# A change to a kernel

A Trainium2 kernel in raw Bass. Each change is traced through the code before it is run; then its result is given, and at the end why.

## The inputs

From the reference program:

~~~python
D_MODEL = 1024
BATCH = 1
SEQ = 256
DEPTH = 1
MEM_LEN = 256
MEM_HEADS = 4
MEM_HEAD_DIM = D_MODEL // MEM_HEADS
A_HEADS = 8
A_HEAD_DIM = 64
A_WIDTH = A_HEADS * A_HEAD_DIM
MOBA_BLOCK = 256
MOBA_TOPK = 3
B_HEADS = 4
B_QK_DIM = 64
B_V_DIM = 2 * B_QK_DIM
B_QK_WIDTH = B_HEADS * 2 * B_QK_DIM
B_WIDTH = B_HEADS * B_V_DIM
MIX_WIDTH = A_WIDTH + B_WIDTH
IN_WIDTH = 3 * A_WIDTH + 2 * B_QK_WIDTH + B_WIDTH
IN_SPLITS = [A_WIDTH, 2 * A_WIDTH, 3 * A_WIDTH, 3 * A_WIDTH + B_QK_WIDTH, 3 * A_WIDTH + 2 * B_QK_WIDTH]
N_ATT_HEADS = A_HEADS + B_HEADS
REL_BUCKETS = 32
REL_MAX_DIST = 128
D_FF = -(-8 * D_MODEL // (3 * 256)) * 256
Q_BLOCK = 128
EPS = 1e-6
NEG_INF = -1e30
DEPTH_2 = 2
N_A = DEPTH_2 // 2
N_B = DEPTH_2 - N_A
N_MEM = 256
HEAD_DIM = 64
RWKV_HEADS = 12
RWKV_DIM = RWKV_HEADS * HEAD_DIM
MEM_DIM = MEM_HEADS * HEAD_DIM
MIX_WIDTH_2 = RWKV_DIM + MEM_DIM
DECAY_LORA = 64
AAA_LORA = 64
MV_LORA = 32
GATE_LORA = 128
A_IN = RWKV_IN + MEM_DIM
MLA_HEADS = 12
def setup_inputs(seed=0):
    out = dict(first_inputs(seed))
    for name, value in second_inputs(seed + 1).items():
        if name != "x":
            out[name + "_2"] = value
    return out
def setup_inputs(seed=0):
    import zlib
    import numpy as np
    out = dict(_drawn_inputs(seed))
    spreads = {}
    factors = {'moba_out_g': 3.377,
     'diff_subln_g': 3.821,
     'cross_norm_g': 8.0,
     'mem_norm_g': 8.0,
     'ffn_norm_g': 3.448,
     'mem_norm_g_2': 8.0,
     'a_norm1_g_2': 2.951,
     'a_aaa_bias_2': 3.092,
     'a_lnx_g_2': 6.161,
     'a_lnx_b_2': 4.619,
     'a_norm2_g_2': 3.496,
     'kv_norm_g_2': 8.0,
     'kv_latent_g_2': 8.0,
     'b_norm1_g_2': 8.0,
     'b_q_norm_g_2': 8.0,
     'b_norm2_g_2': 4.796,
     'final_norm_g_2': 2.857}
    for name, (base, spread) in spreads.items():
        noise = np.random.default_rng([zlib.crc32(name.encode()), seed]).standard_normal(out[name].shape)
        drawn = base * np.exp(spread * noise) if base else spread * noise
        out[name] = __import__('jax').numpy.asarray(drawn.astype(out[name].dtype))
    for name, factor in factors.items():
        out[name] = (out[name] * factor).astype(out[name].dtype)
    return out
~~~

## The kernel

This version passes the check below. Parts that the changes do not touch are left out, as marked.

~~~python
import math
import numpy as np
import concourse.bass as bass
from concourse import mybir
F32 = mybir.dt.float32
F32R = mybir.dt.float32r
I32 = mybir.dt.int32
ACT = mybir.ActivationFunctionType
ALU = mybir.AluOpType
AX = mybir.AxisListType
P = 128
S = 256
# ... lines 13 to 27 left out
C = 64
NC = S // C
LEVELS = 5
SHB = 20
# ... lines 32 to 35 left out
class Signal:
    def __init__(self, nc, name, step=1, **stages):
        self.sem, self.step = nc.alloc_semaphore(name), step
        self.first, self.count, at = {}, stages, 0
        for stage, n in stages.items():
            self.first[stage] = at
            at += n
    def at(self, stage, n):
        assert 0 <= n < self.count[stage], (stage, n)
        return self.sem, self.step * (self.first[stage] + n + 1)
    def all(self, stage):
        return self.at(stage, self.count[stage] - 1)
# ... lines 48 to 50 left out
    def at(self, chain, n):
        return self.chains[chain].at("all", n)
    def all(self, chain):
        return self.chains[chain].all("all")
    def of(self, chain):
        return self.chains[chain].sem
class Steps:
    def __init__(self, nc, engine, name):
        self.engine, self.sem, self.n = engine, nc.alloc_semaphore(name), 0
    def mark(self, instruction):
        instruction.then_inc(self.sem, 1)
        self.n += 1
        return self.n
    def so_far(self):
        return self.sem, self.n
JOBS = {}
# ... lines 67 to 80 left out
AIN_PAIRS = (((18, 19), (20, 21)), ((6, 7), (8, 9)), ((10, 11), (12, 13)), ((0, 1), (2, 3)), ((4, 5),), ((14, 15), (16, 17)))
# ... lines 82 to 125 left out
SHIFTED = [b for pairs in AIN_PAIRS for pair in pairs for b in pair if b < SHB]
# ... lines 127 to 139 left out
class Kernel:
# ... lines 141 to 146 left out
    def signals(self):
        nc = self.nc
        att = ATTENTIONS
        heads = {n: a[0] * a[1] for n, a in att.items()}
# ... lines 151 to 217 left out
        self.qk = Signal(nc, "logits_made", **heads)
        self.biased = Signal(nc, "logits_biased", **{n: heads[n] for n, a in att.items() if a[2]})
        self.maxed = Signal(nc, "logits_maxed", **heads)
        self.exped = Signal(nc, "exps", **heads)
        self.inverse = Signal(nc, "inverse_sums", **iters)
        self.e_turned = Signal(nc, "exps_turned", **iters)
        self.pt = Signal(nc, "weights_t", **iters)
        self.pv = Signal(nc, "values_weighed", **iters)
        self.o = Signal(nc, "heads_out", **iters)
        self.rw_signals()
    def rw_signals(self):
        nc = self.nc
        self.bias_made = Signal(nc, "bias_lines", heads=NH)
        self.line_v = Signal(nc, "bias_lines_by_dve", heads=NH // 2)
        self.line_a = Signal(nc, "bias_lines_by_act", heads=NH // 2)
        self.pe_once = Signal(nc, "pe_products", mixcols=1, cols=1, up=12, squares=1, gate=3, norms=3, rk=3)
# ... lines 234 to 247 stand in the diff
        self.xt_v = ChainSignal(nc, "inverse_ts_added", both)
        self.x_v = ChainSignal(nc, "inverses_turned", both)
        self.kb_p = Signal(nc, "key_rows_turned", chunk=2 * (NC - 1))
        self.kb_a = Signal(nc, "key_rows_kept", chunk=2 * (NC - 1))
        self.rhs_p = ChainSignal(nc, "rhs_made", NC)
        self.rhs_a = ChainSignal(nc, "rhs_kept", NC)
        self.av_p = Signal(nc, "rhs_of_values_made", chunk=2 * (NC - 1))
        self.u_p = ChainSignal(nc, "u_made", NC)
        self.u_a = ChainSignal(nc, "u_kept", NC)
        self.st_p = Signal(nc, "states_made", chunk=NC - 1)
        self.st_v = Signal(nc, "states_kept", chunk=NC - 1)
        self.y_p = Signal(nc, "y_made", chunk=NC)
        self.sq_a = Signal(nc, "y_squares", chunk=NC)
        self.var_p = Signal(nc, "y_variances", chunk=NC)
        self.ln_a = Signal(nc, "y_logs", chunk=NC)
        self.rs_a = Signal(nc, "y_inverse_deviations", chunk=NC)
        self.t_v = Signal(nc, "y_gated", chunk=NC)
        self.o_v = Signal(nc, "y_out", chunk=NC + 1)
        self.o_hi = Signal(nc, "y_out_hi", chunk=NC + 1)
        self.o_lo = Signal(nc, "y_out_lo", chunk=NC + 1)
# ... lines 268 to 276 left out
    def memory(self):
# ... lines 278 to 284 left out
        at = nc.sbuf_base + (-nc.sbuf_base) % 64
# ... lines 286 to 301 left out
        self.masks = self.sb("chunk_masks", [P, 8, C], mybir.dt.bfloat16)
        self.head_of = self.sb("head_of", [P, RWB, RW_HEADS])
        self.same_head, self.centring = self.sb("same_head", [P, P]), self.sb("centring", [P, P])
        self.lnx_eps, self.unit = self.sb("lnx_eps", [P, 1]), self.sb("unit", [P, C])
        self.omk, self.omm = self.sb("one_less_k_a", [P, RWB]), self.sb("one_less_mu", [P, SHB])
        self.middle = self.sb("middle_of_decays", [P, 2])
        self.state_factor = self.sb("state_factor", [P, RWB, NC - 1])
# ... lines 309 to 350 left out
        self.raw = [g[:, 0:2 * S].rearrange("p (k t) -> p k t", k=2) for g in self.gains]
        self.sh, self.qmT = work("shifted", 48, [P, SHB, S]), work("memory_queries", 94, [P, 2, S])
# ... lines 353 to 357 left out
        self.fac, self.rk = work("key_factor", 30, [P, RWB, S]), in_channels("r_k", 6.125, [P, RWB, S])
        self.ar, self.bk = work("a_and_r", 24, [P, RWB, NC, 2 * C]), work("b_and_k", 36, [P, RWB, NC, 2 * C])
        self.gate = self.xn[:, :, 0:RW].rearrange("p t (j s) -> p j t s", s=S)
        self.gated, self.rest = in_channels("gate_and_gain", 6.125, [P, RWB, S]), in_channels("y_rest", 0, [P, RWB, S])
        self.vu = work("v_and_u", 84.5, [P, NC, RW])
        self.g_places = [(h, n, work(f"chunk_products_{h}", kb, [P, n, NC, 2 * C])) for h, n, kb in ((0, 6, 68), (6, 3, 14), (9, 3, 48))]
        self.g = [g[:, i, :, :] for _, n, g in self.g_places for i in range(n)]
        self.kb = [work("key_rows_0", 54, [P, RW]), work("key_rows_1", 57, [P, RW]), in_channels("key_rows_2", 12.25, [P, RW])]
        self.xt = work("inverse_t", 8, [P, NT, RW_HEADS, C])
# ... lines 367 to 407 left out
    def rstd_cols(self, stage):
        if stage in ROW_NORMS:
            return self.row_rstd[:, ROW_NORMS.index(stage), :]
        return self.ch_rstd[:, CH_NORMS.index(stage), 0:2]
# ... lines 412 to 444 left out
        at, w = {"a": (0, 64), "b": (512, P), "c": (0, 256), "l": (0, 64)}.get(tag, (RW, 64))
# ... lines 446 to 464 left out
    def col(self, name, b):
        return self.cols[:, COL_OF[name] + b:COL_OF[name] + b + 1]
Y_BANK, VARIANCE_BANK = (7, 7, 7, 6), (7, 7, 2, 3)
ROW_NORMS = ("mix", "mem", "moba", "mem2", "lat", "qlat")
CH_NORMS = ("cross", "ffn0", "n1", "ffn1", "kvb", "ffn2", "last")
COL_OF, ROWS_LOADED = {}, 0
for _n, _w in (("a_shift_mu_2", SHB * P), ("a_decay_bias_2", RW), ("a_aaa_bias_2", RW), ("a_k_k_2", RW), ("a_k_a_2", RW),
               ("a_r_k_2", RW), ("a_lnx_g_2", RW), ("a_lnx_b_2", RW)):
    COL_OF[_n] = ROWS_LOADED
    ROWS_LOADED += _w // P
def recurrence_order():
    order = []
    for level in range(1, LEVELS + 1):
# ... lines 478 to 487 stand in the diff
    for level in range(1, LEVELS + 1):
        order += [("first", 2, level), ("first", 3, level)] + [(piece, n, 0) for piece, n in beside.pop(0)]
        order += [("second", 2, level), ("second", 3, level)] + [(piece, n, 0) for piece, n in beside.pop(0)]
    order += [(piece, n, 0) for piece, n in (
        ("u", 2), ("memory", 0), ("low", 9), ("state", 2), ("scale", 0), ("low", 10), ("values", 3), ("rhs", 3), ("low", 11), ("before", 2),
        ("scale", 1), ("u", 3), ("low", 12), ("low", 13), ("y", 2), ("before", 3), ("low", 14), ("low", 15), ("y", 3), ("variance", 2), ("way", 0), ("variance", 3), ("way", 1), ("scale", 2), ("scale", 3))]
    return order
def key_side(c):
    return slice(C * (c % 2), C * (c % 2) + C)
def removal_side(c):
    return key_side(c + 1)
def out_parts(c):
    return [(c, 0, RWB)] if c < NC - 1 else [(c, 4, RWB), (c + 1, 0, 4)]
def tensor_program(k):
    nc, PE, bank, ident = k.nc, k.nc.tensor, k.bank, k.ident[:, :]
# ... lines 503 to 508 left out
        for sem, value in after:
# ... lines 510 to 517 left out
    def turned_ready(stage, tok, kk, low):
        n = next(n for n, g in enumerate(TURNS[stage]) if g[0] == tok and g[1] <= kk < g[1] + g[2])
        if (stage, n, low) not in known:
            known.add((stage, n, low))
            PE.wait_ge(*(k.ch_lo if low else k.ch_hi).at(stage, n))
    def split_ready(stage, part, kk, low):
        if (stage, part, kk, low) not in known:
            known.add((stage, part, kk, low))
            PE.wait_ge(*(k.x_lo if low else k.x_hi).at(stage, KT * part + kk))
    PASSES = ((0, k.w_hi), (0, k.w_lo), (1, k.w_hi))
    def product(name, i, x, turned=None, split=None):
        u, k0, n = k.of[name][i]
        _, _, _, _, _, width, pitch = k.units[u]
        banks, first, final = JOBS[name][4], i == 0, i == len(k.of[name]) - 1
        s, segs = u % RING, [(c, min(512, width - c)) for c in range(0, width, 512)]
        PE.wait_ge(k.lo_done, u + 1)
        for tok in range(NT):
            for p_, (low, w) in enumerate(PASSES):
                for kk in range(n):
# ... lines 537 to 540 left out
                    for c, cw in segs:
                        m = matmul(bank[banks[tok * len(segs) + c // 512]][:, 0:cw], x[low][:, k0 + kk, tok * P:(tok + 1) * P],
                                   w[:, s, kk * pitch + c:kk * pitch + c + cw], first and p_ == 0 and kk == 0,
# ... lines 544 to 547 left out
    def first_product(x):
        banks = JOBS["in0"][4]
        PE.wait_ge(k.hi_done, 1)
        for p_, (low, w) in enumerate(((0, k.w_hi), (1, k.w_hi), (0, k.w_lo))):
# ... lines 552 to 574 left out
    def channel_product(name, i, x, turned=None, split=None, between=None):
        u, k0, n = k.of[name][i]
        _, _, _, _, _, width, pitch = k.units[u]
        first, final, tiles = i == 0, i == len(k.of[name]) - 1, width // P
# ... lines 579 to 613 left out
    def kept(name):
# ... lines 615 to 678 left out
    X, M, L, Q = (k.XH, k.XL), (k.MH, k.ML), (k.LH, k.LL), (k.QH, k.QL)
# ... lines 680 to 682 left out
    nc.tensor.transpose(bank[3][:, 0:KT], k.gain_rows[0:KT, :], k.ident[0:KT, 0:KT]).then_inc(k.pe_once.sem, 1)
# ... lines 684 to 688 left out
    for h in range(NH):
# ... lines 690 to 695 left out
        if h >= 6:
            PE.wait_ge(*(k.line_a if h % 2 else k.line_v).at("heads", (h - 6) // 2))
        matmul(b[:, 0:RL], k.tab_hi[:, h:h + 1].to_broadcast((NB, P)), k.hot_r[:, :], True, False)
        matmul(b[:, 0:RL], k.tab_lo[:, h:h + 1].to_broadcast((NB, P)), k.hot_r[:, :], False, True).then_inc(k.bias_made.sem, 1)
    PE.wait_ge(*k.line_v.at("heads", 3))
    PE.wait_ge(*k.line_a.at("heads", 3))
# ... lines 702 to 705 left out
    PE.wait_ge(*k.line_v.all("heads"))
    PE.wait_ge(*k.line_a.all("heads"))
# ... lines 708 to 713 left out
    unit = one_unit(beside, {n: X if n[0] == "i" else M for n in beside}, "in2", {"ck0": "mem"})
    def beside_a(i):
        if i == 4:
# ... lines 717 to 721 left out
            nc.tensor.transpose(bank[3][:, P:P + n], k.gain_rows[0:n, :], k.ident[0:n, 0:n]).then_inc(k.pe_once.sem, 1)
# ... lines 723 to 762 left out
    unit = one_unit(["kv_m0", "kv_m1"], {"kv_m0": M, "kv_m1": M}, "cq0", {"kv_m0": "mem2"})
# ... lines 764 to 865 left out
    for g in range(2):
        name = f"aout{g}"
        way_part(name, 0, range(4), (0, 1), False, ready=None if g else NC - 1).then_inc(k.used, 1)
        way_part(name, 1, range(4), (0, 1, 2, 3), False, True, None if g else NC).then_inc(k.used, 1)
# ... lines 870 to 944 left out
def recurrence_tensor(k, matmul, heads_turned, attention, way_part, projection):
    nc, PE, bank, ident = k.nc, k.nc.tensor, k.bank, k.ident[:, :]
    sh, ar, bk = k.sh, k.ar, k.bk
    def decays(m_):
        for b in range(2 * m_, 2 * m_ + 2) if m_ < 3 else ():
# ... lines 950 to 955 left out
            matmul(bank[4 + b % 2][:, 0:S], k.decay_up[0:64, b * P:(b + 1) * P], sh[0:64, 18, :], True,
                   True).then_inc(k.pe_once.sem, 1)
    def rates(m_):
        for b in range(2 * m_, 2 * m_ + 2) if m_ < 3 else ():
            if b == 0:
                PE.wait_ge(*k.shifted.at("sh", SHIFTED.index(18)))
            if b >= 2:
                PE.wait_ge(*k.act_once.at("lr", b - 2))
            matmul(bank[6 + b % 2][:, 0:S], k.aaa_up[64:P, b * P:(b + 1) * P], sh[64:P, 18, :], True,
                   True).then_inc(k.pe_once.sem, 1)
    def squares_and_gates(m_):
        if m_ == 0:
# ... lines 968 to 972 left out
            m.then_inc(k.pe_once.sem, 1)
        else:
# ... lines 975 to 977 left out
            for j in range(2):
                b = 2 * (m_ - 1) + j
                m = matmul(bank[3 + m_][:, j * S:(j + 1) * S], k.gate_up[:, b * P:(b + 1) * P], sh[:, 19, :], j == 0, j == 1)
            m.then_inc(k.pe_once.sem, 1)
# ... lines 982 to 985 left out
    def norms(m_):
# ... lines 987 to 989 left out
        for n in range(3):
# ... lines 991 to 994 left out
            m.then_inc(k.pe_once.sem, 1)
# ... lines 996 to 1005 left out
    for h in range(0, RW_HEADS, 2):
        if h in (0, 6):
            PE.wait_ge(*k.dve_once.at("r", h // 6))
        if h == 6:
            PE.wait_ge(*k.dve_once.at("rk", 0))
            PE.wait_ge(*k.raw_made.all("ain"))
            for n in range(3):
                matmul(bank[n][:, :].rearrange("p (k t) -> p k t", k=2), k.same_head[:, :], k.rk[:, 2 * n:2 * n + 2, :], True,
                       True).then_inc(k.pe_once.sem, 1)
        if h >= 4:
            PE.wait_ge(*k.g_v.at("heads", h - 3))
        for c in range(NC):
            for q in range(2):
                r0 = 64 * q
                m = matmul(bank[4 + (h + q) % 4][:, c * P:(c + 1) * P], bk[r0:r0 + 64, h // 2, c, :], ar[r0:r0 + 64, h // 2, c, :], c == 0,
                           c == NC - 1)
                if c == NC - 1:
                    m.then_inc(k.g_p.sem, 1)
    PE.wait_ge(*k.act_once.all("rk"))
    PE.wait_ge(*k.o.all("m0"))
    for piece, n, level in recurrence_order():
        if piece == "first":
            q, m, h0 = n % 2, n // 2, 6 * (n % 2)
            at = LEVELS * m + level - 1
            PE.wait_ge(*k.x_v.at(f"q{q}", at))
            for j in range(6):
                for e in range(2):
                    c, side = 2 * m + e, removal_side(e)
                    mm = matmul(bank[2 * q][side, j * C:(j + 1) * C], k.g[h0 + j][side, c, 0:C], k.xi[q][side, j, :], j == 0, j == 5)
            mm.then_inc(k.w_p.of(f"q{q}"), 1)
        elif piece == "second":
            q, m, h0 = n % 2, n // 2, 6 * (n % 2)
            at = LEVELS * m + level - 1
            PE.wait_ge(*k.w_v.at(f"q{q}", at))
            for j in range(6):
                for e in range(2):
                    side = removal_side(e)
                    mm = matmul(bank[2 * q + 1][side, j * C:(j + 1) * C], k.w[q][side, j, :], k.xt[side, m, h0 + j, :], j == 0, j == 5)
            mm.then_inc(k.xt_p.of(f"q{q}"), 1)
# ... lines 1045 to 1050 stand in the diff
            else:
                PE.wait_ge(*k.act_once.at("v", 2 * n - 3))
            tok, blocks = n // 2, ((0, 1, 2, 3), (4, 5))[n % 2]
            for i, b in enumerate(blocks):
                mm = matmul(bank[6 + n % 2][:, i * P:(i + 1) * P], sh[:, 2 * RWB + b, tok * P:(tok + 1) * P], k.centring[:, :],
                            i == 0, i == len(blocks) - 1)
            mm.then_inc(k.ht_turned.sem, 1)
        elif piece == "keys":
            PE.wait_ge(*(k.kb_a.at("chunk", 2 * n - 1) if n else k.g_v.all("heads")))
            for j, blocks in enumerate(((0, 1, 2, 3), (4, 5))):
                for i, b in enumerate(blocks):
                    mm = nc.tensor.transpose(bank[4 + j][:, i * P:(i + 1) * P], bk[:, b, n, :], ident)
                mm.then_inc(k.kb_p.sem, 1)
        elif piece in ("values", "rhs"):
            rows, out_rows, last = key_side(n), removal_side(n), n % 2
# ... lines 1066 to 1087 left out
        elif piece == "u":
            rows = removal_side(n)
# ... lines 1090 to 1093 left out
            for q in range(2):
                for b in range(RWB):
                    mm = matmul(bank[4 + q][rows, b * C:(b + 1) * C], k.xt[rows, n // 2, 2 * b + q, :], k.rhs[rows, q, b, :], b == 0,
                                b == RWB - 1)
                mm.then_inc(k.u_p.of(f"q{q}"), 1)
        elif piece == "state":
# ... lines 1100 to 1110 left out
        elif piece == "before":
            if n == 0:
                PE.wait_ge(*k.kb_a.all("chunk"))
            elif n == 1:
                PE.wait_ge(*k.ln_a.at("chunk", 0))
            elif n == 2:
# ... lines 1117 to 1155 left out
def vector_program(k):
    nc, V, bank = k.nc, k.nc.vector, k.bank
# ... lines 1158 to 1188 left out
    def gained(stage, n, rows):
        tok, k0, m = TURNS[stage][n]
        V.wait_ge(*k.turned.at(stage, n))
        V.tensor_tensor(rows[:, k0:k0 + m, tok * P:(tok + 1) * P],
                        bank[k.turn_bank(stage, n)][:, 0:m * P].rearrange("p (k t) -> p k t", k=m),
                        k.gain_cols(stage)[:, k0:k0 + m].unsqueeze(2).to_broadcast((P, m, P)), ALU.mult).then_inc(k.x_gained.sem, 1)
# ... lines 1195 to 1228 left out
        V.scalar_tensor_tensor(out=low[:, b, :], in0=k.x[:, b, :], scalar=k.split_gain(stage, part, b), in1=hi[:, b, :].bitcast(F32),
                               op0=ALU.mult, op1=ALU.subtract).then_inc(k.x_lo.sem, 1)
    def add(name, made, n, b, ending):
        V.wait_ge(*((k.used, ending + 1) if n == made - 1 else k.blocks.at(name, n)))
        V.tensor_tensor(k.x[:, b:b + 2, :], k.product_bank(name, n).rearrange("p (k t) -> p k t", k=2), k.x[:, b:b + 2, :],
                        ALU.add).then_inc(k.added.sem, 1)
    def residual(name, b0=0):
        stage = RESIDUAL[name]
        made, ending = (4, k.of[name + "d"][-1][0]) if len(JOBS[name]) == 2 else (2, k.of[name][-1][0])
        for n in range(made):
            add(name, made, n, b0 + 2 * n, ending)
            if stage == "last" and n == 2:
                V.wait_ge(*k.ch_squares.at("last", 1))
                V.tensor_tensor(k.sq["last"][:, 0:2, :], k.sq["last"][:, 0:2, :], k.sq["last"][:, 2:4, :],
                                ALU.add).then_inc(k.sums.sem, 1)
# ... lines 1244 to 1253 left out
    def sum_blocks(stage, j=0):
        V.wait_ge(*k.ch_squares.at(stage, 9 if j else 1))
        V.tensor_reduce(out=k.R[:, j, :], in_=k.sq[stage + "_2" * j][:, :, :].rearrange("p k t -> p t k"), axis=AX.X,
                        op=ALU.add).then_inc(k.sums.sem, 1)
    def mean_squares(stage):
        n = 4 if stage == "n1" else 2
        V.wait_ge(*k.ms.all(stage))
        V.tensor_copy(k.ch_ms[:, CH_NORMS.index(stage), 0:n], bank[4 if stage == "last" else 7][:, 0:n]).then_inc(k.ms_kept.sem, 1)
# ... lines 1262 to 1264 left out
    def attention(tag, between=None, finish=None):
# ... lines 1266 to 1269 left out
        def inverse(i):
# ... lines 1271 to 1280 left out
            V.wait_ge(*k.dve.so_far())
            k.dve.mark(V.tensor_scalar(stat(h + 1)[:, 6:8], stat(h + 1)[:, 4:6], k.lamb[:, 5:6], None, ALU.mult))
            E, E1 = k.exps(tag, h), k.exps(tag, h + 1)
            for tok in range(NT):
                a, z = off[tok], off[tok] + spans[tok]
                V.wait_ge(*k.dve.so_far())
                k.dve.mark(V.tensor_scalar(E1[:, a:z], E1[:, a:z], stat(h + 1)[:, 6 + tok:7 + tok], None, ALU.mult))
                V.wait_ge(*k.dve.so_far())
# ... lines 1289 to 1293 left out
        for i in range(n + 2 + (finish is not None)):
            if i < n:
                for h in range(i * step, (i + 1) * step):
                    V.wait_ge(*k.qk.at(tag, h))
                    b, scale = bank[4 + h % 2], k.scale_of(tag)
                    if bias:
# ... lines 1300 to 1306 left out
                        V.scalar_tensor_tensor(out=L, in0=b[:, 0:total], scalar=scale, in1=k.head_bias(tag, h), op0=ALU.mult,
                                               op1=ALU.add).then_inc(k.biased.sem, 1)
# ... lines 1309 to 1318 left out
                    if not bias:
                        V.wait_ge(*k.dve.so_far())
# ... lines 1321 to 1326 left out
            if 2 <= i < n + 2 and step == 1:
# ... lines 1328 to 1330 left out
                V.tensor_tensor(k.head_out(tag, j), bank[k.values_bank(tag, j)][:, 0:NT * dv].rearrange("p (t d) -> p t d", t=NT),
                                stat(j)[:, 4:6].unsqueeze(2).to_broadcast((P, NT, dv)), ALU.mult).then_inc(k.o.sem, 1)
# ... lines 1333 to 1348 left out
    V.wait_ge(*k.pe_once.at("mixcols", 0))
# ... lines 1350 to 1362 left out
    for h in range(0, NH, 2):
        V.wait_ge(*k.bias_made.at("heads", h))
# ... lines 1365 to 1373 left out
    V.tensor_reduce(out=k.lamb[:, 0:2], in_=k.lprod[:, :, :], axis=AX.X, op=ALU.add).then_inc(k.dve_once.sem, 1)
    V.wait_ge(*k.act_once.all("lam"))
    k.dve.mark(V.tensor_tensor(k.lamb[:, 4:5], k.lamb[:, 3:4], k.lamb[:, 2:3], ALU.subtract))
    V.wait_ge(*k.dve.so_far())
    V.tensor_scalar(k.lamb[:, 5:6], k.lamb[:, 4:5], -LAMBDA_INIT, None, ALU.add).then_inc(k.dve_once.sem, 1)
# ... lines 1379 to 1381 left out
    unit = one_unit(["in3", "in4", "in5", "ck0", "ck1", "cv0", "cv1"], rows_of)
    def beside_a(i):
        if i == 4:
            V.wait_ge(k.io_const, 64)
            for side in (slice(0, C), slice(C, P)):
                for dst, src, n in ((0, 0, 2), (2, 12, 1), (3, 6, 5)):
                    V.tensor_copy(k.masks[side, dst:dst + n, :], k.wide_masks[side, src:src + n, side]).then_inc(k.dve_once.sem, 1)
            V.wait_ge(*k.pe_once.at("cols", 0))
# ... lines 1390 to 1439 left out
    unit = one_unit(["kv_m0", "kv_m1"], memory_values)
# ... lines 1441 to 1485 left out
        V.scalar_tensor_tensor(out=k.x[:, b, :], in0=k.x[:, b, :], scalar=k.gain_cols("final", b), in1=k.R[:, 0, :], op0=ALU.mult,
                               op1=ALU.mult).then_inc(k.x1.sem, 1)
# ... lines 1488 to 1490 left out
    V.wait_ge(*k.dve.so_far())
# ... lines 1492 to 1494 left out
    V.wait_ge(*k.dve.so_far())
    k.dve.mark(V.tensor_scalar(around, angle, 1.0 / (2 * math.pi), magic, ALU.mult, ALU.add))
    V.wait_ge(*k.dve.so_far())
    k.dve.mark(V.tensor_scalar(around, around, magic, None, ALU.subtract))
    src = angle
    for part in (6.28125, 0.0019350051879882812, 2 * math.pi - 6.28125 - 0.0019350051879882812):
        V.wait_ge(*k.dve.so_far())
        k.dve.mark(V.scalar_tensor_tensor(out=red, in0=around, scalar=-part, in1=src, op0=ALU.mult, op1=ALU.add))
        src = red
    pi = 3.1415925
    V.wait_ge(*k.dve.so_far())
    V.tensor_scalar(red, red, pi, -pi, ALU.min, ALU.max).then_inc(k.dve_once.sem, 1)
    V.wait_ge(*k.act_once.at("abs", 0))
    V.tensor_scalar(rope[:, 3, :, :], rope[:, 3, :, :], -1.0, math.pi / 2, ALU.mult, ALU.add).then_inc(k.dve_once.sem, 1)
# ... lines 1509 to 1528 left out
    def rotate(src, heads, stage):
        for tok in range(NT):
            if tok:
                V.wait_ge(*k.dve.so_far())
# ... lines 1533 to 1537 left out
            V.wait_ge(*k.dve.so_far())
            k.dve.mark(V.tensor_tensor(t1, k.tmp[:, 0, 0:heads, :], k.tmp[:, 1, 0:heads, :], ALU.subtract))
            V.tensor_tensor(t2, k.tmp[:, 2, 0:heads, :], k.tmp[:, 3, 0:heads, :], ALU.add).then_inc(k.dve_once.sem, 1)
# ... lines 1541 to 1575 left out
def recurrence_vector(k, attention, product, low_part, split):
    nc, V, bank, sh = k.nc, k.nc.vector, k.bank, k.sh
# ... lines 1578 to 1580 left out
    def raw_pair(g, n):
# ... lines 1582 to 1587 left out
        at = SHIFTED.index(b)
        if at >= 4:
            V.wait_ge(*k.shifted.at("sh", at - 3))
        V.tensor_tensor(k.raw[at // 2 % 2], made, R, ALU.mult).then_inc(k.raw_made.sem, 1)
    def shift_pair(g, n):
        for b in AIN_PAIRS[g][n]:
            at = SHIFTED.index(b)
            V.wait_ge(*k.raw_made.at("ain", raw_of(g, n)))
            V.wait_ge(*k.kept.at("sh", at))
            V.scalar_tensor_tensor(out=sh[:, b, 1:S], in0=k.raw[at // 2 % 2][:, at % 2, 0:S - 1], scalar=k.col("a_shift_mu_2", b),
                                   in1=sh[:, b, 1:S], op0=ALU.mult, op1=ALU.add).then_inc(k.shifted.sem, 1)
# ... lines 1599 to 1615 left out
    for b in range(RWB):
        V.wait_ge(*k.act_once.at("sig", b))
        V.tensor_tensor_scan(out=cs[:, b, :, :].rearrange("p c t -> p (c t)"), data0=k.reset[:, :, :].rearrange("p c t -> p (c t)"),
                             data1=k.sig[:, b, :, :].rearrange("p c t -> p (c t)"), initial=0.0, op0=ALU.mult,
                             op1=ALU.add).then_inc(k.dve_once.sem, 1)
    product("ain3", 1)
    V.wait_ge(*k.pe_once.at("squares", 0))
# ... lines 1623 to 1630 left out
    for b in range(RWB):
        V.wait_ge(*k.pe_once.at("norms", b // 2))
        V.scalar_tensor_tensor(out=kk[:, b, :], in0=kB[:, b, :], scalar=k.col("a_k_k_2", b),
                               in1=bank[4 + b // 2][:, b % 2 * S:(b % 2 + 1) * S], op0=ALU.mult, op1=ALU.mult).then_inc(k.dve_once.sem, 1)
# ... lines 1635 to 1653 left out
    def keys(half, e):
        return pairs[:, 6 * half:6 * half + 6, 3 * C * e:3 * C * e + C]
    def products(half):
# ... lines 1657 to 1659 left out
        k.dve.mark(V.scalar_tensor_tensor(out=removals(half), in0=of_chunks(kk, half), scalar=-1.0, in1=decays(k.down, half, 0),
                                          op0=ALU.mult, op1=ALU.mult))
        k.dve.mark(V.tensor_tensor(additions(half), of_chunks(lr, half), decays(k.up, half, 1), ALU.mult))
        for e in range(2):
            k.dve.mark(V.tensor_tensor(keys(half, e), of_chunks(kB, half)[:, :, e, :], decays(k.up, half, 1)[:, :, e, :], ALU.mult))
    def beside_m0(i):
        if i == 0:
            products(0)
        if i == 1:
            products(1)
            V.tensor_tensor(k.state_factor[:, :, :], k.down[:, :, 0:NC - 1, C:C + 1].rearrange("p b c o -> p b (c o)"),
                            k.up[:, :, 1:NC, 0:1].rearrange("p b c o -> p b (c o)"), ALU.mult).then_inc(k.dve_once.sem, 1)
        if i == 2:
            V.wait_ge(*k.shifted.at("sh", SHIFTED.index(5)))
            V.wait_ge(*k.dve.so_far())
# ... lines 1675 to 1679 left out
        if i == 4:
            for b in range(RWB):
                r = V.scalar_tensor_tensor(out=k.rk[:, b, :], in0=rB[:, b, :], scalar=k.col("a_r_k_2", b), in1=kB[:, b, :], op0=ALU.mult,
# ... lines 1683 to 1688 left out
    def side_columns(n):
        return k.masks[:, n:n + 1, :].to_broadcast((P, 6, C))
    def masked(h):
        V.wait_ge(*k.g_p.at("heads", h))
        V.tensor_tensor(k.g[h][:, :, :], bank[4 + h % 4][:, :].rearrange("p (c z) -> p c z", c=NC),
                        k.masks[:, 0:2, :].rearrange("p a t -> p (a t)").unsqueeze(1).to_broadcast((P, NC, 2 * C)),
                        ALU.mult).then_inc(k.g_v.sem, 1)
    def first_inverse(n):
        m, h0 = n // 2, 6 * (n % 2)
        V.wait_ge(*k.g_v.at("heads", h0 + 5))
        if n == 0:
            V.wait_ge(*k.pe_once.all("rk"))
        for e in range(2):
            side, c = removal_side(e), 2 * m + e
            for first, n_, g in k.g_places:
                if h0 <= first < h0 + 6:
                    k.dve.mark(V.tensor_tensor(k.xt[side, m, first:first + n_, :], g[side, :, c, 0:C],
                                               k.masks[side, 2:3, :].to_broadcast((C, n_, C)), ALU.mult))
        V.wait_ge(*k.dve.so_far())
        V.tensor_tensor(k.xt[:, m, h0:h0 + 6, :], k.xt[:, m, h0:h0 + 6, :], k.unit[:, :].unsqueeze(1).to_broadcast((P, 6, C)),
                        ALU.add).then_inc(k.xt0.sem, 1)
    def turn(n):
        q, m, h0 = n % 2, n // 2, 6 * (n % 2)
        V.transpose(k.xi[q][:, :, :].rearrange("p h t -> p (h t)"),
                    k.xt[:, m, h0:h0 + 6, :].rearrange("p h t -> p (h t)")).then_inc(k.x_v.of(f"q{q}"), 1)
    V.wait_ge(*k.dve_once.all("r"))
    for half in range(2):
        for h in range(6 * half, 6 * half + 6):
            masked(h)
# ... lines 1718 to 1730 stand in the diff
                            ALU.mult).then_inc(k.w_v.of(f"q{q}"), 1)
        elif piece == "second":
            q, m, h0, at = n % 2, n // 2, 6 * (n % 2), LEVELS * (n // 2) + level - 1
            V.wait_ge(*k.xt_p.at(f"q{q}", at))
            xt = k.xt[:, m, h0:h0 + 6, :]
            V.tensor_tensor(xt, bank[2 * q + 1][:, 0:6 * C].rearrange("p (h t) -> p h t", h=6), xt, ALU.add).then_inc(k.xt_v.of(f"q{q}"), 1)
            if level < LEVELS:
# ... lines 1738 to 1744 stand in the diff
            V.tensor_tensor(rest[:, :, :], rest[:, :, :], sh[:, 2 * RWB:3 * RWB, :], ALU.mult).then_inc(k.dve_once.sem, 1)
        elif piece == "rest":
            V.wait_ge(*k.act_once.all("gate"))
            V.wait_ge(*k.dve_once.at("rest", 0))
            for b in range(RWB):
                r = V.scalar_tensor_tensor(out=rest[:, b, :], in0=rest[:, b, :], scalar=k.col("a_lnx_b_2", b),
                                           in1=k.gate[:, b // 2, b % 2, :], op0=ALU.add, op1=ALU.mult)
                if b < RWB - 1:
                    k.dve.mark(r)
            r.then_inc(k.dve_once.sem, 1)
        elif piece == "state":
            V.wait_ge(*k.st_p.at("chunk", n))
            V.tensor_tensor(k.state[:, n + 1, :, :], bank[6][:, 0:RWB * C].rearrange("p (b v) -> p b v", b=RWB),
                            k.state_factor[:, :, n:n + 1].to_broadcast((P, RWB, C)), ALU.mult).then_inc(k.st_v.sem, 1)
        elif piece == "low":
            low_part(k.of["aout0"][0][0] + n // 4, n % 4)
        elif piece in ("rhs", "u") and n >= 2:
            kept_by_dve(k, piece, n)
        elif piece == "memory":
# ... lines 1764 to 1766 left out
        elif piece == "y":
# ... lines 1768 to 1771 left out
        elif piece == "scale":
            V.wait_ge(*k.rs_a.at("chunk", n))
            V.wait_ge(*k.t_v.at("chunk", n))
            V.wait_ge(*k.dve_once.all("rest"))
            tokens = slice(n * C, (n + 1) * C)
            for part, b0, b1 in out_parts(n):
                ys, rs = (x[:, b0 * C:b1 * C] for x in (k.ys[n], k.ysq[n % 2]))
                k.dve.mark(V.tensor_tensor(ys, ys, rs, ALU.mult))
                V.wait_ge(*k.dve.so_far())
                ys = ys.rearrange("p (b t) -> p b t", t=C)
                V.tensor_tensor(ys, ys, rest[:, b0:b1, tokens], ALU.add).then_inc(k.o_v.sem, 1)
# ... lines 1783 to 1788 left out
def kept_by_dve(k, piece, n):
    V, made = k.nc.vector, k.bank[5][removal_side(n), 0:RWB * C].rearrange("p (b v) -> p b v", b=RWB)
    if piece == "rhs":
        V.wait_ge(*k.rhs_p.at("q1", n))
        V.tensor_copy(k.rhs[removal_side(n), 1, :, :], made).then_inc(k.rhs_a.of("q1"), 1)
# ... lines 1794 to 1796 left out
def solutions(k, n, q):
    return k.vu[removal_side(n), n, :].rearrange("p (b q v) -> p b q v", q=2, v=C)[:, :, q, :]
def scalar_program(k):
    nc, A, bank = k.nc, k.nc.scalar, k.bank
# ... lines 1801 to 1931 left out
    for h in range(1, NH, 2):
        A.wait_ge(*k.bias_made.at("heads", h))
# ... lines 1934 to 1937 left out
    for tile, (at, n) in enumerate(((P, P), (0, S))):
# ... lines 1939 to 1947 left out
    unit = one_unit(["in3", "in4", "in5", "ck0", "ck1", "cv0", "cv1"], rows_of)
    def beside_a(i):
        if i == 5:
            A.wait_ge(k.io_mem[0], 16)
            A.wait_ge(*k.dve_once.all("masks"))
# ... lines 1953 to 1994 left out
    unit = one_unit(["kv_m0", "kv_m1"], memory_keys)
# ... lines 1996 to 2084 left out
def recurrence_scalar(k, attention, product, hi, split):
    A, bank, sh = k.nc.scalar, k.bank, k.sh
    def keep_pair(g, n):
        A.wait_ge(*k.raw_made.at("ain", raw_of(g, n)))
        for b in AIN_PAIRS[g][n]:
            at = SHIFTED.index(b)
            A.activation(sh[:, b, :], k.raw[at // 2 % 2][:, at % 2, :], ACT.Copy, scale=k.omm[:, b:b + 1]).then_inc(k.kept.sem, 1)
    A.wait_ge(*k.pool_once.all("less"))
    keep_pair(0, 0)
    A.wait_ge(*k.shifted.at("sh", SHIFTED.index(18)))
    A.activation(sh[0:64, 18, :], sh[0:64, 18, :], ACT.Tanh).then_inc(k.act_once.sem, 1)
    A.wait_ge(*k.shifted.at("sh", SHIFTED.index(19)))
    A.activation(sh[:, 19, :], sh[:, 19, :], ACT.Sigmoid).then_inc(k.act_once.sem, 1)
# ... lines 2098 to 2102 left out
    for b in range(RWB):
        A.wait_ge(*k.pe_once.at("up", b))
        A.activation(k.sig[:, b, :, 1:C + 1], bank[4 + b % 2][:, 0:S].rearrange("p (c t) -> p c t", c=NC), ACT.Sigmoid,
                     bias=k.col("a_decay_bias_2", b)).then_inc(k.act_once.sem, 1)
# ... lines 2107 to 2109 left out
    for b in range(RWB):
        A.wait_ge(*k.pe_once.at("up", RWB + b))
        A.activation(k.lr[:, b, :], bank[6 + b % 2][:, 0:S], ACT.Sigmoid, bias=k.col("a_aaa_bias_2", b)).then_inc(k.act_once.sem, 1)
    A.wait_ge(*k.shifted.at("sh", SHIFTED.index(11)))
# ... lines 2114 to 2127 left out
    for n in range(3):
        A.wait_ge(*k.pe_once.at("gate", n))
# ... lines 2130 to 2145 left out
    for n in range(3):
        A.wait_ge(*k.pe_once.at("rk", n))
        A.activation(k.rest[:, 2 * n:2 * n + 2, :], bank[n][:, :].rearrange("p (t s) -> p t s", t=2), ACT.Copy).then_inc(k.act_once.sem, 1)
# ... lines 2149 to 2155 left out
    for piece, n, level in recurrence_order():
# ... lines 2157 to 2166 left out
        elif piece == "rhs":
            side = removal_side(n)
# ... lines 2169 to 2197 left out
    A = k.nc.scalar
# ... lines 2199 to 2202 left out
def gpsimd_program(k):
    nc, G, t = k.nc, k.nc.gpsimd, k.t
    def load_gain(name):
        nc.gpsimd.dma_start(k.gain_of(name), t[GAINS[name][1]].to_broadcast((P, GAINS[name][2]))).then_inc(k.io_gain[GAINS[name][0] % 2], 16)
    def power(stage, n, ms, eps, factor=None):
# ... lines 2208 to 2212 left out
        G.wait_ge(*k.pool.so_far())
# ... lines 2214 to 2223 left out
    def channel_norm(stage):
# ... lines 2225 to 2227 left out
        G.wait_ge(*k.pool.so_far())
# ... lines 2229 to 2232 left out
    def channel_norm_twice():
# ... lines 2234 to 2236 left out
        for out, in0, in1, op in ((0, 0, None, ALU.pow), (2, 0, 0, ALU.mult)):
            G.wait_ge(*k.pool.so_far())
            k.pool.mark(G.tensor_tensor(rstd[:, out:out + 2], rstd[:, in0:in0 + 2],
                                        k.minus_half[:, 0:2] if in1 is None else rstd[:, in1:in1 + 2], op))
        G.wait_ge(*k.pool.so_far())
        k.pool.mark(G.tensor_tensor(rstd[:, 2:4], rstd[:, 2:4], ms[:, 2:4], ALU.mult))
        G.wait_ge(*k.pool.so_far())
        k.pool.mark(G.tensor_scalar(rstd[:, 2:4], rstd[:, 2:4], EPS, None, ALU.add))
        G.wait_ge(*k.pool.so_far())
        k.pool.mark(G.tensor_tensor(rstd[:, 2:4], rstd[:, 2:4], k.minus_half[:, 0:2], ALU.pow))
        G.wait_ge(*k.pool.so_far())
# ... lines 2248 to 2253 left out
    G.wait_ge(*k.pool.so_far())
    G.affine_select(out=k.ident[:, :], in_=k.ident[:, :], compare_op=ALU.not_equal, fill=1.0, base=0, pattern=[[-1, P]],
                    channel_multiplier=1).then_inc(k.pool_once.sem, 1)
# ... lines 2257 to 2264 left out
    for side in (slice(0, C), slice(C, P)):
        G.wait_ge(*k.pool.so_far())
        k.pool.mark(G.memset(k.same_head[side, side], 1.0))
        k.pool.mark(G.tensor_copy(k.unit[side, :], k.ident[side, side]))
    G.wait_ge(*k.pool.so_far())
    k.pool.mark(G.tensor_scalar(k.centring[:, :], k.same_head[:, :], -1.0 / C, None, ALU.mult))
    G.wait_ge(*k.pool.so_far())
    G.tensor_tensor(k.centring[:, :], k.centring[:, :], k.ident[:, :], ALU.add).then_inc(k.pool_once.sem, 1)
    inverse_rms("mix")
    for h in range(0, NH, 4):
        G.wait_ge(*k.line_v.at("heads", h // 2 + 1))
        G.wait_ge(*k.line_a.at("heads", h // 2 + 1))
# ... lines 2277 to 2282 left out
    nc.gpsimd.dma_start(k.freq[:, :], t["inv_freq"].to_broadcast((P, 16))).then_inc(k.io_const, 16)
# ... lines 2284 to 2295 left out
    G.tensor_scalar(k.omm[:, :], k.cols[:, COL_OF["a_shift_mu_2"]:COL_OF["a_shift_mu_2"] + SHB], -1.0, 1.0, ALU.mult,
                    ALU.add).then_inc(k.pool_once.sem, 1)
    G.tensor_scalar(k.omk[:, :], k.cols[:, COL_OF["a_k_a_2"]:COL_OF["a_k_a_2"] + RWB], -1.0, 1.0, ALU.mult,
                    ALU.add).then_inc(k.pool_once.sem, 1)
# ... lines 2300 to 2304 left out
            power("sub", n, k.rstd2[:, n:n + 1], EPS, (1.0 - LAMBDA_INIT) ** -2)
    G.wait_ge(*k.pv.all("b"))
    nc.gpsimd.dma_start(k.mem2[:, :, :], t["mem_2"].rearrange("(t p) d -> p t d", p=P)).then_inc(k.io_mem[1], 16)
    inverse_rms("mem2")
    channel_norm("cross")
    channel_norm("ffn0")
    G.wait_ge(k.used, k.of["ff0d"][-1][0] + 1)
    for dst, name in ((k.decay_up[:, :], "a_decay_up_2"), (k.aaa_up[64:P, :], "a_aaa_up_2"), (k.gate_up[:, :], "a_gate_up_2"),
                      (k.head_of_t[:, :], "head_of_t")):
        nc.gpsimd.dma_start(dst, t[name]).then_inc(k.io_lora, 16)
    channel_norm_twice()
    G.memset(k.sig[:, :, :, 0:1], 0.0).then_inc(k.pool_once.sem, 1)
# ... lines 2317 to 2322 stand in the diff
    channel_norm("ffn1")
    channel_norm("kvb")
    k.pool.mark(G.memset(k.causal[:, :], 0.0))
    for c0, w, base in ((0, P, 0), (P, S, P)):
        G.wait_ge(*k.pool.so_far())
        z = G.affine_select(out=k.causal[:, c0:c0 + w], in_=k.causal[:, c0:c0 + w], compare_op=ALU.is_ge, fill=NEG, base=base,
                            pattern=[[-1, w]], channel_multiplier=1)
        if c0 == 0:
            k.pool.mark(z)
    z.then_inc(k.pool_once.sem, 1)
    inverse_rms("lat")
    inverse_rms("qlat")
    G.wait_ge(*k.dve_once.all("k_turned"))
    for tok in range(NT):
        G.tensor_copy(k.kcat[:, tok, :].rearrange("p (h d) -> p h d", d=QK)[:, :, 64:96],
                      k.ckr[:, tok, 256:288].unsqueeze(1).to_broadcast((P, MLA_HEADS, 32))).then_inc(k.pool_once.sem, 1)
    channel_norm("ffn2")
    channel_norm("last")
def sync_program(k):
# ... lines 2342 to 2347 left out
    for half in range(2):
        cols = slice(512 * half, 512 * half + 512)
        for tok, rows in enumerate((k.last_rows_v, k.last_rows_a)):
# ... lines 2351 to 2367 left out
PLAIN = ("x", "mem", "mem_2", "positions_2", "rel_bias_table", "a_shift_mu_2", "a_decay_bias_2", "a_aaa_bias_2",
# ... lines 2369 to 2378 left out
def triangle_masks():
    r, c = np.arange(P)[:, None], np.arange(P)[None, :]
    masks = [r < c, r <= c, r < c, r <= c, r > c]
    for level in range(7):
        size = 1 << level
        masks.append((r // (2 * size) == c // (2 * size)) & (r // size > c // size))
    masks.append(masks[5].T)
    return np.stack(masks, axis=1).astype(np.float32)
# ... lines 2387 to 2393 left out
def place_unit(unit, spec, arrays):
# ... lines 2395 to 2436 left out
~~~

## The check

Each version is built for the chip and then run in the instruction-level simulator with its race detector on. The run must end, and the outputs must be finite and agree with the reference within bounds. A version can fail by a data race, a semaphore race, a deadlock, NaN or inf, wrong values, a read of memory that it has not written, or a refusal by the build. The simulator fills memory that was never written with NaN and refuses most reads of bytes that still belong to an earlier tile.

## Change 1, to the kernel above

~~~diff
--- before.py
+++ after.py
@@ -234,14 +234,15 @@
         self.pool_once = Signal(nc, "pool_made", ident=1, half=1, ones=2, blocks=1, less=2, sig0=1, reset=1, causal=1, k_rot=2)
         self.act_once = Signal(nc, "act_made", table=2, lam=1, tanh=2, sig=6, lr=6, squares=1, factor=1, sqrt=1, gate=3, e1=1, e2=1, rk=3,
                                gated=1, v=8, sin=1, abs=1, cos=1, kcat=2)
-        self.kept, self.shifted = Signal(nc, "tokens_kept", sh=SHB), Signal(nc, "tokens_shifted", sh=SHB)
+        self.kept, self.shifted = Signal(nc, "tokens_kept", sh=SHB), Signal(nc, "tokens_shifted", sh=SHB - 4)
         self.dve_once = Signal(nc, "dve_made", neg=1, mixcols=1, table=1, lam=3, masks=6, cols=3, scans=6, nrm=2,
                                kkn=6, kn=1, lrk=1, sf=1, r=2, rk=1, rest=2, angle=1, half=1,
                                k_turned=2, q_turned=2)
         both = 2 * LEVELS
         self.g_p = Signal(nc, "chunk_products", heads=RW_HEADS)
         self.g_v = Signal(nc, "chunk_products_masked", heads=RW_HEADS)
-        self.xt0 = Signal(nc, "inverse_t_first", batch=4)
+        self.xt0 = Signal(nc, "inverse_t_first", batch=2)
+        self.xt0_g, self.v_shifted = Signal(nc, "inverse_t_first_by_gpsimd", batch=2), Signal(nc, "values_shifted", v=4)
         self.w_p = ChainSignal(nc, "steps_made", both)
         self.w_v = ChainSignal(nc, "steps_masked", both)
         self.xt_p = ChainSignal(nc, "inverse_ts_made", both)
@@ -478,10 +479,10 @@
         order += [("first", 0, level), ("first", 1, level)]
         order += [("rows", 2 * level - 4, 0)] if 2 <= level < 4 else []
         order += [("high", level - 1, 0)] if level <= 4 else []
-        order += [("keys", level - 2, 0)] if 2 <= level < NC + 1 else [("batch", 2, 0)] if level == 1 else []
+        order += [("keys", level - 2, 0)] if 2 <= level < NC + 1 else []
         order += [("second", 0, level), ("second", 1, level)]
         order += [("rows", 2 * level - 3, 0)] if 2 <= level < 4 else []
-        order += [("batch", 3, 0)] if level == 1 else [("rest", level - 2, 0)] if level < 4 else []
+        order += [("rest", level - 2, 0)] if 2 <= level < 4 else []
     beside = [[("rhs", 0), ("low", 0)], [("u", 0), ("low", 1)], [("state", 0), ("low", 2)], [("values", 1), ("rhs", 1), ("low", 3)],
               [("u", 1), ("low", 4)], [("before", 0), ("y", 0), ("low", 5)], [("state", 1), ("variance", 0), ("low", 6)],
               [("before", 1), ("y", 1), ("low", 7)], [("values", 2), ("rhs", 2)], [("variance", 1), ("low", 8)]]
@@ -1045,6 +1046,7 @@
         elif piece == "rows":
             if n == 0:
                 PE.wait_ge(*k.shifted.all("sh"))
+                PE.wait_ge(*k.v_shifted.all("v"))
                 PE.wait_ge(*k.pool_once.at("blocks", 0))
             if n < 2:
                 PE.wait_ge(*k.g_v.all("heads"))
@@ -1718,13 +1720,9 @@
         first_inverse(half)
         V.wait_ge(*k.xt0.at("batch", half))
         turn(half)
-    shift_pair(5, 0)
-    shift_pair(5, 1)
     rest = k.rest
     for piece, n, level in recurrence_order():
-        if piece == "batch":
-            first_inverse(n)
-        elif piece == "first":
+        if piece == "first":
             q, at = n % 2, LEVELS * (n // 2) + level - 1
             V.wait_ge(*k.w_p.at(f"q{q}", at))
             V.tensor_tensor(k.w[q][:, :, :], bank[2 * q][:, 0:6 * C].rearrange("p (h t) -> p h t", h=6), side_columns(2 + level),
@@ -1738,7 +1736,7 @@
                 V.wait_ge(*k.xt_v.at(f"q{q}", at))
                 turn(n)
             elif n < 2:
-                V.wait_ge(*k.xt0.at("batch", n + 2))
+                V.wait_ge(*k.xt0_g.at("batch", n))
                 turn(n + 2)
         elif piece == "rest" and n == 0:
             V.wait_ge(*k.act_once.all("rk"))
@@ -2317,6 +2315,30 @@
     k.pool.mark(G.memset(k.reset[:, :, :], 1.0))
     G.wait_ge(*k.pool.so_far())
     G.memset(k.reset[:, :, 0:1], 0.0).then_inc(k.pool_once.sem, 1)
+    for n, b in enumerate(AIN_PAIRS[5][0] + AIN_PAIRS[5][1]):
+        at = SHIFTED.index(b)
+        G.wait_ge(*k.kept.at("sh", at))
+        earlier = k.raw[at // 2 % 2][:, at % 2, 0:S - 1]
+        k.pool.mark(G.tensor_scalar(earlier, earlier, k.col("a_shift_mu_2", b), None, ALU.mult))
+        G.wait_ge(*k.pool.so_far())
+        G.tensor_tensor(k.sh[:, b, 1:S], k.sh[:, b, 1:S], earlier, ALU.add).then_inc(k.v_shifted.sem, 1)
+    G.wait_ge(*k.v_shifted.all("v"))
+    for n in range(2):
+        h0 = 6 * n
+        if n:
+            G.wait_ge(*k.xt0_g.at("batch", 0))
+        G.wait_ge(*k.g_v.at("heads", h0 + 5))
+        G.wait_ge(*k.pe_once.all("rk"))
+        for e in range(2):
+            side, c = removal_side(e), 2 + e
+            for first, n_, g in k.g_places:
+                if h0 <= first < h0 + 6:
+                    G.wait_ge(*k.pool.so_far())
+                    k.pool.mark(G.tensor_tensor(k.xt[side, 1, first:first + n_, :], g[side, :, c, 0:C],
+                                                k.masks[side, 2:3, :].to_broadcast((C, n_, C)), ALU.mult))
+        G.wait_ge(*k.pool.so_far())
+        G.tensor_tensor(k.xt[:, 1, h0:h0 + 6, :], k.xt[:, 1, h0:h0 + 6, :], k.unit[:, :].unsqueeze(1).to_broadcast((P, 6, C)),
+                        ALU.add).then_inc(k.xt0_g.sem, 1)
     G.wait_ge(*k.o_v.all("chunk"))
     load_gain("lat")
     load_gain("q")
~~~

### Trace

1. Hunks in order.
   - Signals: `shifted` shrinks from 20 to 16 counts and `xt0` from 4 to 2; `xt0_g` (2) and `v_shifted` (4) are new.
   - `recurrence_order`: both "batch" pieces go.
   - PE "rows" 0: gains a wait on `v_shifted.all("v")`.
   - DVE: `shift_pair(5, 0)`, `shift_pair(5, 1)` and the batch branch go.
   - DVE "second" at the last level: waits on `xt0_g` instead of `xt0`.
   - Pool: after the `reset` memsets, it shifts sh blocks 14 to 17 using `raw`, then builds `xt[:, 1, ...]`.

2. Do the `shifted` indices still fit? Flattening AIN_PAIRS with b < 20 gives SHIFTED = [18,19,6,7,8,9,10,11,12,13,0,1,2,3,4,5,14,15,16,17]. Blocks 14 to 17 have indices 16 to 19. Printed uses are index(18)=0, index(19)=1, index(11)=7 and index(5)=15, all below 16. The raw pair waits on `at - 3`. The line choosing its b is left out. The slot `at // 2 % 2` alternates, so pair (at, at+1) must outlast pair (at-4, at-3), which makes at the first of a pair: 16 gives 13 and 18 gives 15. The assert holds. The remaining DVE shifts increment exactly 16 times, so `shifted.all` is reachable.

3. Pool shift, first trip: b=14, at=16, slot 8%2=0, half 0. `G.wait_ge(*k.kept.at("sh", 16))` is value 17. ACT increments `kept` with the activation that reads this raw half and writes `sh[:, 14, :]`, after its own wait on `raw_made`. Pool's in-place multiply therefore follows both the DVE write and the ACT read. Then `k.pool.so_far()` is waited before the add reads `earlier`. Middle trip: b=16, at=18, slot 1, half 0, value 19. Last: b=17, at=19, slot 1, half 1, value 20. The four raw halves are distinct. The arithmetic equals mu*raw[t-1] + kept[t], with column 0 untouched, as the removed DVE line did.

4. Could a DVE raw write hit a half Pool still uses? The last raw pair (at=18) goes to slot 1 and waits for `shifted` index 15, the previous user of that slot. No later raw pair exists in AIN_PAIRS. `raw` aliases `gains`; the next printed gain load is on Pool, after `v_shifted.all("v")` and `o_v.all("chunk")`. That reuse is closed.

5. `k.col("a_shift_mu_2", b)` is an SBUF [P, 1] fp32 scalar, and Pool has already read those columns for `k.omm`. All Pool operands are in SBUF: raw, sh, g, masks, unit, xt. The Trainium skill's PSUM page bars Pool from PSUM only, and none is touched. Each core works on its own partitions, so nothing crosses cores; dependent Pool steps have waits anyway.

6. Who reads sh blocks 14 to 17? PE "rows" reads `sh[:, 2 * RWB + b, ...]`; its n == 0 wait now covers all four values. The DVE reader is `V.tensor_tensor(rest[:, :, :], rest[:, :, :], sh[:, 2 * RWB:3 * RWB, :], ALU.mult)`. The diff shows only `act_once.all("rk")` in front of it, and DVE no longer does this shift itself. Is the read a race?

7. Run the order. Level 1: first 0, first 1, high 0, second 0, second 1. Level 2: first 0, first 1, rows 0, high 1, keys 0, second 0, second 1, rows 1, rest 0. PE meets `v_shifted.all("v")` in rows 0, before it issues the level-2 "second" products. Those increment `xt_p` at index 1. DVE executes `V.wait_ge(*k.xt_p.at(f"q{q}", at))` with at=1 for q=0 and q=1 before it reaches rest 0. The chain Pool add, `v_shifted`, PE wait, PE product, `xt_p`, DVE wait, read is complete. The missing direct wait is covered on every schedule.

8. Pool batch, n=0: h0=0, `g_v.at("heads", 5)`; e=0 uses side 64:128 with c=2, e=1 uses side 0:64 with c=3. Only place (0, 6) qualifies. n=1: h0=6, `g_v.at("heads", 11)`, places (6, 3) and (9, 3). Shapes are [64, n_, 64] on all three operands. These match `first_inverse` for m=1. DVE writes g, ordered by `g_v`. DVE also writes masks long before, and `dve_once.all("r")` on DVE precedes `masked`, so Pool inherits that. Pool itself wrote `unit`, and later `so_far` waits cover it.

9. The old batches ran after level-1 `w_p`; the new ones may run earlier. Is the upper half of `xt` (work offsets 11 to 14 KiB) still someone's? `first_inverse(0)` already writes the lower half after `g_v` head 5 and `pe_once.all("rk")`. The PE rk products come after its `raw_made.all("ain")` wait, hence after the projection products have been read out. Pool waits for the same two signals. The 14 KiB chunk products start exactly where `xt` ends (2*12*64*4 = 6144 bytes from 8 KiB), and `v` blocks sit at 60 to 66 KiB. Other overlays at 11 to 14 KiB are left out, so only this common guard can be checked.

10. Consumers of `xt` m=1. DVE at level 5 waits `xt0_g.at("batch", n)` for n=0, 1, values 1 and 2, then `turn(n + 2)` makes `x_v` index 5. PE "first" for n=2, 3 at level 1 waits for at=5, and "second" waits for `w_v` 5, which follows. The Pool add precedes both. `xt0` keeps two increments and two waits at batches 0 and 1.

11. Is there a cycle? Pool needs `kept` from ACT, `g_v` from DVE and `rk` from PE. All three come before the recurrence pieces and need nothing new from Pool. PE rows 0 needs only the Pool shifts; DVE level 5 needs only the Pool batches. Pool's later `o_v.all("chunk")` wait comes after both. Each new semaphore has Pool as its only incrementer, so no wait can be met by a foreign increment.

12. Nothing found fails. The riskiest new access is the DVE multiply reading the Pool-shifted values in rest 0, closed by `V.wait_ge(*k.xt_p.at(f"q{q}", at))` behind PE's `v_shifted` wait. Residual risk lies in the left-out overlays around `xt` and in `gains`. The forecast is a pass.

Verdict before the run: it passes the check (chance of passing: 82 in 100).

### Result

The version passed the check. It also gave the right result on a Trainium2 chip.

## Why change 1 passed

A near version was refused by the build:

~~~text
ValueError: I-13240: Engine Pool is invalid for TensorScalarPtr instruction. Must be DVE. A scalar_tensor_tensor runs only on the Vector engine (DVE), and the compiler refuses the program. Use nc.vector.scalar_tensor_tensor
  line 2446, in kernel: units = build(nc, t, out, TOTAL_UNITS)
  line 2375, in build: gpsimd_program(k)
  line 2321, in gpsimd_program: G.scalar_tensor_tensor(out=k.sh[:, b, 1:S], in0=k.raw[at // 2 % 2][:, at % 2, 0:S - 1], scalar=k.col("a_shift_mu_2", b),
~~~

From that version to this one:

~~~diff
--- before.py
+++ after.py
@@ -2319,8 +2319,13 @@
         at = SHIFTED.index(b)
         G.wait_ge(*k.kept.at("sh", at))
-        G.scalar_tensor_tensor(out=k.sh[:, b, 1:S], in0=k.raw[at // 2 % 2][:, at % 2, 0:S - 1], scalar=k.col("a_shift_mu_2", b),
-                               in1=k.sh[:, b, 1:S], op0=ALU.mult, op1=ALU.add).then_inc(k.v_shifted.sem, 1)
+        earlier = k.raw[at // 2 % 2][:, at % 2, 0:S - 1]
+        k.pool.mark(G.tensor_scalar(earlier, earlier, k.col("a_shift_mu_2", b), None, ALU.mult))
+        G.wait_ge(*k.pool.so_far())
+        G.tensor_tensor(k.sh[:, b, 1:S], k.sh[:, b, 1:S], earlier, ALU.add).then_inc(k.v_shifted.sem, 1)
+    G.wait_ge(*k.v_shifted.all("v"))
     for n in range(2):
         h0 = 6 * n
+        if n:
+            G.wait_ge(*k.xt0_g.at("batch", 0))
         G.wait_ge(*k.g_v.at("heads", h0 + 5))
         G.wait_ge(*k.pe_once.all("rk"))
@@ -2329,4 +2334,5 @@
             for first, n_, g in k.g_places:
                 if h0 <= first < h0 + 6:
+                    G.wait_ge(*k.pool.so_far())
                     k.pool.mark(G.tensor_tensor(k.xt[side, 1, first:first + n_, :], g[side, :, c, 0:C],
                                                 k.masks[side, 2:3, :].to_broadcast((C, n_, C)), ALU.mult))
~~~

The easiest break is engine legality: a fused multiply-add moved from DVE to Pool. The near version issued it as `G.scalar_tensor_tensor(out=k.sh[:, b, 1:S], ...)`. The build refused it: "Engine Pool is invalid for TensorScalarPtr instruction. Must be DVE". That rule comes from the message.

This version splits the work into `G.tensor_scalar(earlier, earlier, ...)` and `G.tensor_tensor(k.sh[:, b, 1:S], k.sh[:, b, 1:S], earlier, ALU.add)`, with `G.wait_ge(*k.pool.so_far())` between them. The build accepted both. Multiplying in place is safe because `kept.at("sh", at)` follows ACT's read of that raw half, and no later raw pair takes the slot.

Moving the work also needs ordering. PE waits for `v_shifted.all("v")` in rows 0. The DVE multiply in rest 0 is covered through the level-2 `xt_p` wait. `xt0_g` precedes `turn(n + 2)`.

In the inverse batch, the product on `side` 64:128 starts at partition 64 and the add starts at 0, so different Q7 cores can serve the same partitions. The `so_far` wait before the add closes that. That wait is in both versions. Apart from the one between the multiply and the add, the waits that the repair adds stand before the batches and before each product; the near version without them got no further than the build, so no run shows what they prevent.

The trace in hindsight. The forecast was right. Step 7 settles the hardest ordering doubt, the rest 0 read, by its chain through `v_shifted` and `xt_p`. Step 5 is false in "Each core works on its own partitions, so nothing crosses cores": cores count from the operand's start, so the product at partition 64 puts partitions 64 to 79 on core 0, while the add starting at 0 puts them on core 4. Its fallback, that dependent steps have waits, holds. Step 5 also tested memory space only, missing the opcode rule that refused the near version. Step 2 leaned on a left-out line for b, and step 9 on left-out overlays; the pass shows no conflict there in the runs made.

To carry over. When elementwise work moves from DVE to Pool, check that each instruction form is allowed on Pool, not only that its operands are in SBUF. Then check for a wait between Pool steps whose operands start at different partitions.
